# A change to a kernel

A Trainium2 kernel in raw Bass. Each change is traced through the code before it is run; then its result is given, and at the end why.

## The inputs

From the reference program:

~~~python
D_MODEL = 1024
BATCH = 1
SEQ = 256
DEPTH = 2
N_MIXERS = 2
N_MLSTM_LAYERS = (DEPTH + N_MIXERS - 1) // N_MIXERS
N_ATTN_LAYERS = DEPTH // N_MIXERS
MLSTM_HEADS = 4
MLSTM_QK_DIM = D_MODEL // (2 * MLSTM_HEADS)
MLSTM_V_DIM = D_MODEL // MLSTM_HEADS
MLSTM_CHUNK = 128
MLSTM_N_GATES = 4 * MLSTM_HEADS
MLSTM_IN_WIDTH = 2 * MLSTM_HEADS * MLSTM_QK_DIM + 2 * D_MODEL + MLSTM_N_GATES
FGATE_BIAS_LO = 3.0
FGATE_BIAS_HI = 6.0
ATTN_HEAD_DIM = 64
ATTN_Q_HEADS = D_MODEL // ATTN_HEAD_DIM
ATTN_KV_HEADS = 4
ATTN_GROUP = ATTN_Q_HEADS // ATTN_KV_HEADS
WINDOW = 128
ATTN_BLOCK = 128
ATTN_IN_WIDTH = (ATTN_Q_HEADS + 2 * ATTN_KV_HEADS) * ATTN_HEAD_DIM
ROPE_THETA = 10000.0
D_FF = -(-(8 * D_MODEL) // (3 * 256)) * 256
EPS = 1e-6
DEPTH_2 = 1
N_META = 16
BLOCK_Q = 128
RMS_EPS = 1e-6
MLA_HEADS = 16
MLA_Q_RANK = 256
MLA_KV_RANK = 128
MLA_NOPE_DIM = 64
MLA_ROPE_DIM = 32
MLA_V_DIM = 64
MLA_WIDTH = MLA_HEADS * MLA_V_DIM
FOX_HEADS = 16
FOX_HEAD_DIM = 64
def setup_inputs(seed=0):
    out = dict(first_inputs(seed))
    for name, value in second_inputs(seed + 1).items():
        if name != "x":
            out[name + "_2"] = value
    return out
def setup_inputs(seed=0):
    import zlib
    import numpy as np
    out = dict(_drawn_inputs(seed))
    spreads = {}
    factors = {'mlstm_norm_w': 3.129, 'attn_sink': 40.634, 'norm_ffn_w': 3.12}
    for name, (base, spread) in spreads.items():
        noise = np.random.default_rng([zlib.crc32(name.encode()), seed]).standard_normal(out[name].shape)
        drawn = base * np.exp(spread * noise) if base else spread * noise
        out[name] = __import__('jax').numpy.asarray(drawn.astype(out[name].dtype))
    for name, factor in factors.items():
        out[name] = (out[name] * factor).astype(out[name].dtype)
    return out
~~~

## The kernel

This version passes the check below. Parts that the changes do not touch are left out, as marked.

~~~python
from contextlib import ExitStack
import numpy as np
import concourse.bass as bass
from concourse import mybir
from concourse.alu_op_type import AluOpType as ALU
F32 = mybir.dt.float32
F32R = mybir.dt.float32r
I32 = mybir.dt.int32
ACT = mybir.ActivationFunctionType
AX = mybir.AxisListType.X
P = 128
R = 2
S = P * R
M = 16
L = M + S
D = 1024
KT = D // P
# ... lines 18 to 23 left out
NH = 16
FB = 11
TWO_PI = 2.0 * np.pi
C_MQ, C_MK, C_MV, C_MO, C_MOUT = 0, 1, 2, 4, 6
C_FFN = (8, 24)
C_AKV, C_AQ, C_AOUT = 19, 20, 22
C_C0, C_FK, C_FQ, C_FV, C_ZM, C_GA, C_BRM, C_ZF, C_GB, C_BRF, C_OUT = 35, 36, 38, 40, 42, 43, 46, 48, 49, 52, 54
N_CHUNKS = 56
STRIDE = {"zm": 2, "ga": 2, "zf": 3, "gb": 1}
U_GATES, U_DOWN, U_K, U_V, U_Q = 0, (1, 23), 45, 46, 47
# ... lines 34 to 36 left out
for _name, _n in (("norm_mix0", 8), ("norm_mix1", 8), ("norm_ffn0", 8), ("norm_ffn1", 8), ("mlstm_norm", 8),
                  ("pre_norm", 8), ("norm_final", 8), ("q_norm", 2), ("kv_norm", 1), ("b_gate", 4), ("fox_b", 1), ("inv_freq", 1),
# ... lines 39 to 41 left out
N_PC = _at
L0_CONST = 2 * P + H0 * P
L1_CONST = R * S
# ... lines 45 to 50 stand in the diff
RIDERS += [[("fq", 2 * n), ("fq", 2 * n + 1)] for n in range(4)]
RIDERS += token_major("fv", ts=(0, 1, 2)) + token_major("zm", (0,)) + token_major("ga", (0,))
RIDERS += token_major("zm", (1,)) + token_major("ga", (1,)) + token_major("brm") + token_major("zf", (0,)) + token_major("gb") + token_major("zf", (1,))
# ... lines 54 to 78 left out
USE = acc_plan()
# ... lines 80 to 82 left out
ST_TILES = {"x0": 8, "m_out": 8, "f0": 8, "x1": 8, "a_out": 8, "f1": 8, "u": 8, "cqkv": 3, "o_mla": 8, "o_fox": 8, "mixed": 8}
# ... lines 84 to 101 left out
ST = {}
_at = 0
for _name, _n in ST_TILES.items():
    ST[_name] = _at
# ... lines 106 to 108 left out
def two_blocks(nc, w_main, w_side, params, rows, c_l0, c_l1, c_b2, ident_d, x_d, meta_d, pos_d, out_d):
    ctx = ExitStack()
    with ctx:
# ... lines 112 to 115 left out
        bank = [ctx.enter_context(nc.psum_tensor(f"bank{i}", [P, 512], F32)) for i in range(8)]
# ... lines 117 to 127 left out
        x_hi = sb("x_hi", [P, KT, L], F32R)
        x_lo = sb("x_lo", [P, KT, L], F32R)
# ... lines 130 to 133 left out
        stat = sb("stat", [P, 32])
        small = sb("small", [P, 42])
        ffn_nat = sb("ffn_nat", [P, 2, R, 256])
        zero_r = g_hi[:, 512:512 + P]
        arena = sb("arena", [P, 17232])
        def ar(off, *shape):
            n = int(np.prod(shape))
            v = arena[:, off:off + n]
            names = "abcd"[:len(shape)]
            if len(shape) == 1:
                return v
            return v.rearrange(f"p ({' '.join(names)}) -> p {' '.join(names)}", **dict(zip(names[1:], shape[1:])))
        def pcol(name, k=0, n=1):
            return par[:, PC[name] + k:PC[name] + k + n]
# ... lines 148 to 151 left out
        cst_h = g_hi[:, :].rearrange("p (k t) -> p k t", k=3)
        cst_l = g_lo[:, :].rearrange("p (k t) -> p k t", k=3)
        XN = ar(4224, R, D)
# ... lines 155 to 171 left out
        cosT, sinT, a_o = ar(14720, S), ar(14976, S), ar(6272, R, D)
        a_sw, a_tmp, ang = ar(8320, 2, S), ar(8832, 2, S), ar(9344, 3, S)
        pos_i = ar(11648, S).bitcast(I32)
        a_sm, a_pt = ar(10112, 2, R, S), ar(11136, 4, P)
        fkT, fqT, f_v, f_vm = ar(0, 8, L), ar(2176, 8, S), s_raw[:, :, :], ar(6272, D)
        kT, v_m, v_mm = ar(7296, NH, L), ar(11648, R, D), ar(13696, D)
        o_fox, y_mix = ar(7296, R, D), ar(9344, R, D)
# ... lines 179 to 189 stand in the diff
        ncum = ffn_flat[0:NH, 512:512 + L]
        cum_hl, cum_sel = g_hi[:, 0:L], g_lo[:, 0:NH]
        r_row = ffn_nat[:, :, :, :].rearrange("p a r n -> p (a r n)")[:, 0:L]
        z_t = ffn_nat[:, :, :, :].rearrange("p a r n -> p a (r n)")
        row_g = ar(6272, D)
# ... lines 195 to 198 left out
        acc_ready = [sem("acc_ready0"), sem("acc_ready1")]
        acc_free = [sem("acc_free0"), sem("acc_free1")]
        tp_ready, st_hi_ok, st_lo_ok = sem("tp_ready"), sem("st_hi_ok"), sem("st_lo_ok")
        xn_ready = sem("xn_ready")
        h_ready, h_half = sem("h_ready"), sem("h_half")
# ... lines 204 to 206 left out
        hg_ok = sem("hg_ok")
        rs_ok, rb_ps = sem("rs_ok"), sem("rb_ps")
        ss_ok = sem("ss_ok")
        in_landed, meta_landed, c0_landed, c1_landed, c2_landed = (
            sem("in_landed"), sem("meta_landed"), sem("c0_landed"), sem("c1_landed"), sem("c2_landed"))
# ... lines 212 to 227 left out
        k_ok, vz_ok, cum_ok = sem("k_ok"), sem("vz_ok"), sem("cum_ok")
        f_ps, f1_ok, f2_ok, ncum_ok, kpe_ps, kp_ok, kr_ps = (
            sem(n) for n in ("f_ps", "f1_ok", "f2_ok", "ncum_ok", "kpe_ps", "kp_ok", "kr_ps"))
# ... lines 231 to 233 left out
        def _(sp):
# ... lines 235 to 256 left out
            def ffn(layer):
                c0, u0 = C_FFN[layer] + 2, U_DOWN[layer] + 2
# ... lines 259 to 276 left out
            for i, (r, part) in enumerate(OUT_PARTS):
                sp.wait_ge(z_ok, Z_GATED + i + 1)
                sp.dma_start(out_rows[:, r, part], XN[:, r, part]).then_inc(out_landed, 16)
            sp.wait_ge(out_landed, 16 * len(OUT_PARTS))
        @block.gpsimd
        def _(pool):
# ... lines 283 to 290 left out
            for hh in range(H0):
# ... lines 292 to 305 left out
                pool.tensor_scalar(og, og, 1.0, None, ALU.add).then_inc(og1_ok, 1)
            pool.wait_ge(h_ready, 1)
            pool.dma_start(hm[0:M, :], meta_d).then_inc(meta_landed, 16)
            pool.dma_start(a_mask, c_l1.rearrange("p (r s) -> p r s", r=R)).then_inc(c1_landed, 16)
            pool.dma_start(pos_i[:, :], pos_d.to_broadcast([P, S])).then_inc(pos_landed, 16)
            pool.wait_ge(h_ready, 3)
# ... lines 312 to 320 stand in the diff
        def _(pe):
            def mm3(out, ah, al, bh, bl, first, last):
                pe.matmul(out, ah, bh, start=first, stop=False)
# ... lines 324 to 346 left out
            def part_b(c, key, b, t0, k0=0, k1=KT):
                bank_ = acc_wait(key) if k0 == 0 else acc[USE[key] % 2]
                for k in range(k0, k1):
                    if k % 4 == 0:
                        pe.wait_ge(w_lo_ok, 2 * c + k // 4 + 1)
                    ins = mm3(bank_[:, 0:L - t0], w_hi[:, c % 2, k, b * P:(b + 1) * P], w_lo[:, c % 2, k, b * P:(b + 1) * P],
                              x_hi[:, k, t0:L], x_lo[:, k, t0:L], k == 0, k == KT - 1)
                if k1 == KT:
                    done(ins, key)
# ... lines 356 to 358 left out
            def to_stationary(name, src, sem_, value, meta=None, ks=None):
                if sem_ is not None:
                    pe.wait_ge(sem_, value)
                for k in range(ST_TILES[name]) if ks is None else ks:
                    n = ST[name] + k
                    if n >= 2:
                        pe.wait_ge(st_lo_ok, n if tp_bank(n) is tp_bank(n - 1) else n - 1)
                    b = tp_bank(n)
                    if meta is not None:
                        pe.transpose(b[:, 0:M], meta(k), ident[0:M, 0:M])
                    for r in range(R):
                        ins = pe.transpose(b[:, M + r * P:M + (r + 1) * P], src(r, k), ident[:, :])
                    ins.then_inc(tp_ready, 1)
# ... lines 372 to 384 left out
            def st_wait(name, k=None):
                pe.wait_ge(st_lo_ok, ST[name] + (ST_TILES[name] if k is None else k + 1))
# ... lines 387 to 397 left out
            def rows_ready(value):
                return {0: lambda: pe.wait_ge(xn_ready, value)}
# ... lines 400 to 480 left out
            def ffn(layer, mixer):
                name, c0, u0 = f"ffn{layer}", C_FFN[layer], U_DOWN[layer]
                n0 = USE[(name, 0, 0)]
                def up(f, j, transposes):
                    slot = (c0 + j) % 2
                    for r in range(R):
                        b_ = (n0 + r) % 2
                        pe.wait_ge(acc_free[b_], (n0 + r) // 2 + f)
                        for k in range(KT):
                            if r == 0 and k % 4 == 0:
                                pe.wait_ge(w_lo_ok, 2 * (c0 + f) + k // 4 + 1)
# ... lines 492 to 505 left out
                def down(f, first=False, final=False):
                    pe.wait_ge(g_lo_ok, FB * layer + f + 1)
# ... lines 508 to 532 left out
                for k in range(KT):
# ... lines 534 to 536 left out
                    st_wait(f"f{layer}", k)
# ... lines 538 to 541 left out
                    if k % 4 == 0:
                        pe.wait_ge(w_lo_ok, 2 * c0 + k // 4 + 1)
# ... lines 544 to 557 left out
            streamed("x1", residual_rows, {0: lambda: pe.wait_ge(h_half, 1), 4: lambda: pe.wait_ge(h_ready, 2)},
                     [tiles_a(C_AKV, ("av", r), r, 256, 512) for r in range(R)])
            part_b(C_AKV, ("ak", 0), 0, M)
            pe.wait_ge(rs_ok, 2)
# ... lines 562 to 616 left out
            def tile_c0(i, t):
                return lambda k: part_a(C_C0, ("c0", i), t, k, k + 1, n1=KC0)
            pe.wait_ge(um_lo, 1)
            streamed("u", residual_rows, {0: lambda: pe.wait_ge(h_half, 2), 4: lambda: pe.wait_ge(h_ready, 4)},
                     [tile_c0(0, 2), tile_c0(1, 0)])
            part_a(C_C0, ("c0", 2), 1, 0, KT, n1=KC0)
            pe.wait_ge(ru_ok, 1)
# ... lines 624 to 631 stand in the diff
                ins = pe.transpose(bank[4][0:NH, a:a + n], cn[0:n, t, 448:464], ident[0:n, 0:n])
            ins.then_inc(f_ps, 1)
# ... lines 634 to 645 stand in the diff
                pe.wait_ge(s_lo_ok, U_K + 1)
                sl = U_K % 2
                done(mm3(b[:, 0:L], s_hi[:, sl, p * P:(p + 1) * P], s_lo[:, sl, p * P:(p + 1) * P],
                         cst_h[:, 2, :], cst_l[:, 2, :], True, True), ("uk", p))
# ... lines 650 to 737 left out
            pe.wait_ge(k_ok, 1)
# ... lines 739 to 791 left out
        def _(act):
            def split_main(c, slot):
                for g in range(2):
                    act.wait_ge(w_landed[g], 16 * c + 16)
                    act.activation(w_hi[:, slot, 4 * g:4 * g + 4, :], w_raw[:, g, :, :], ACT.Copy).then_inc(w_hi_ok, 1)
            def split_side(u, after=None):
                act.wait_ge(s_landed[u % 2], 16 * (u // 2 + 1))
                if after is not None:
                    act.wait_ge(acc_ready[USE[after] % 2], USE[after] // 2 + 1)
                act.activation(s_hi[:, u % 2, :], s_raw[:, u % 2, :], ACT.Copy).then_inc(s_hi_ok, 1)
# ... lines 802 to 805 left out
            def freed(ins, key):
                ins.then_inc(acc_free[USE[key] % 2], 1)
                if key in LAST and [key] not in RIDERS and LAST[key] + 2 < N_CHUNKS:
                    split_main(LAST[key] + 2, LAST[key] % 2)
# ... lines 810 to 812 left out
            def split_st(name, hi, scale=None, a=M, ks=None, after=None):
                for k in range(ST_TILES[name]) if ks is None else ks:
                    n = ST[name] + k
                    act.wait_ge(tp_ready, n + 1)
                    if after is not None and k == 0:
                        act.wait_ge(*after)
                    sc = 1.0 if scale is None else scale(k)
                    act.activation(hi(k), tp_bank(n)[:, a:L], ACT.Copy, scale=sc).then_inc(st_hi_ok, 1)
            def sums(name, src, after, value, scratch=XN):
                act.wait_ge(after, value)
                for r in range(R):
                    ins = act.activation(scratch[:, r, :], src[:, r, :], ACT.Square, accum_out=stat[:, r:r + 1])
                ins.then_inc(ss_ok, 1)
            def x_tile(t, a=M):
                return lambda k: t[:, k, a:L]
# ... lines 828 to 835 left out
            def split_half(c, slot, g):
                act.wait_ge(w_landed[g], 16 * c + 16)
                act.activation(w_hi[:, slot, 4 * g:4 * g + 4, :], w_raw[:, g, :, :], ACT.Copy).then_inc(w_hi_ok, 1)
# ... lines 839 to 858 left out
            for b in range(4):
                carry(mkT[:, b, :], ("mk", b), S)
                if b == 1:
# ... lines 862 to 864 left out
                    act.activation(row_b[0:H0, :, :], row_b[0:H0, :, :], ACT.Ln, bias=1.0).then_inc(fe_ok, 1)
            for c in range(2):
                for r in range(R):
                    if c == 0:
                        carry(v_aug[:, r, 0:2, 0:DV], ("mv", c, r))
                        act.wait_ge(kn_ps, r + 1)
                        act.activation(m_kn[:, r, :, :], bank[4][:, :].rearrange("p (a b) -> p a b", a=H0), ACT.Copy).then_inc(kn_ok, 1)
# ... lines 872 to 878 left out
            act.activation(mcol[:, 16:40], bank[5][:, 16:40], ACT.Exp).then_inc(mc_ok, 1)
            def squares(hh):
                act.wait_ge(n_done, 2 * hh + 2)
                for r in range(R):
                    ins = act.activation(m_sq[:, 4 * r + hh, :], XN[:, r, hh * DV:(hh + 1) * DV], ACT.Square,
                                         accum_out=stat[:, 4 * (hh // 2) + 2 * r + hh % 2:4 * (hh // 2) + 2 * r + hh % 2 + 1])
                if hh % 2:
                    ins.then_inc(ss_ok, 1)
            for hh in range(H0):
# ... lines 888 to 890 left out
                act.activation(m_ei[:, :, :], bank[2][:, 0:2 * P], ACT.Exp).then_inc(ei_ok, 1)
# ... lines 892 to 904 left out
                for d in range(2):
# ... lines 906 to 909 left out
                    act.activation(m_c[:, d, :], bank[5][:, 0:VW], ACT.Copy).then_inc(c_ok, 1)
                for r in range(R):
                    n = 4 * hh + 2 * r
                    act.wait_ge(rd_ok, 2 * hh + r + 1)
                    act.activation(XN[:, r, hh * DV:(hh + 1) * DV], n_bank[2 * r][:, 0:DV], ACT.Copy,
                                   scale=small[:, 2:3]).then_inc(hf_ok, 1)
# ... lines 916 to 918 left out
            def mixer_out(name, c, ffn_st, gain):
# ... lines 920 to 923 left out
                scale = lambda k: pcol(gain, k)
# ... lines 925 to 928 left out
            def ffn(layer, after):
                c0, u0, n0 = C_FFN[layer], U_DOWN[layer], USE[(f"ffn{layer}", 0, 0)]
                def gate(f):
                    for r in range(R):
                        act.wait_ge(acc_ready[(n0 + r) % 2], (n0 + r) // 2 + f + 1)
                        act.activation(ffn_nat[:, 0, r, :], acc[(n0 + r) % 2][:, 0:256], ACT.Silu,
                                       scale=stat[:, 24 + r:25 + r]).then_inc(silu_ok, 1)
                def turned(f):
                    act.wait_ge(g_tp, FB * layer + f + 1)
                    act.activation(ffh, bank[2][:, :], ACT.Copy).then_inc(g_hi_ok, 1)
                def block_(f, j, last=False):
                    turned(f - 1)
# ... lines 941 to 946 stand in the diff
                        act.wait_ge(s_landed[slot], 16 * (f + (u0 + s) // 2 + 1))
                        act.activation(s_hi[:, slot, :], s_raw[:, slot, :], ACT.Copy).then_inc(s_hi_ok, 1)
                act.wait_ge(rs_ok, 1 + 2 * layer)
                gate(0)
                split_main(c0 + 2, c0 % 2)
                with act.Fori(0, (FB - 1) // 2 - 1) as i:
                    block_(2 * i + 1, 1)
                    block_(2 * i + 2, 2)
                if layer == 0:
                    act.wait_ge(ang_ok, 1)
                    act.activation(sinT, ang[:, 0, :], ACT.Sin)
                    act.activation(cosT, ang[:, 1, :], ACT.Sin).then_inc(tab_ok, 1)
# ... lines 959 to 971 stand in the diff
                if i >= 2:
                    act.wait_ge(rot_ok, i - 1)
                for q in range(4):
                    ins = act.activation(a_sw[32 * (q ^ 1):32 * (q ^ 1) + 32, i % 2, :], b[32 * q:32 * q + 32, 0:S], ACT.Copy)
                ins.then_inc(sw_ok, 1)
                if key in LAST:
                    split_main(LAST[key] + 2, LAST[key] % 2)
# ... lines 979 to 988 left out
            act.activation(um[0:M, :], hm[0:M, :], ACT.Square, accum_out=stat[0:M, 0:1]).then_inc(ss_ok, 1)
# ... lines 990 to 993 left out
            def exps(n, tiles, s0, sink=None):
                act.wait_ge(nm_ok, n + 1)
                for r in range(R):
                    ins = act.activation(tiles(r), tiles(r), ACT.Exp, bias=small[:, s0 + 2 + r:s0 + 3 + r],
                                         accum_out=small[:, s0 + 4 + r:s0 + 5 + r])
# ... lines 999 to 1001 left out
            for n in range(-1, NH):
# ... lines 1003 to 1005 left out
                if n == 3:
                    act.wait_ge(um_g, 1)
                    act.activation(x_hi[:, :, 0:M], m_tmp, ACT.Copy).then_inc(um_hi, 1)
# ... lines 1009 to 1013 left out
                if n >= 0:
                    act.wait_ge(pt_ps, n + 1)
                    if n:
                        act.wait_ge(o_ps, n)
                    act.activation(a_pt[:, :, :], bank[5][:, :].rearrange("p (a b) -> p a b", a=4), ACT.Copy).then_inc(pt_ok, 1)
# ... lines 1019 to 1071 stand in the diff
                    i = ZN[key]
                    if i >= 2:
                        act.wait_ge(z_ok, z_count(i - 2))
                    act.activation(z_t[:, i % 2, :], b[:, :], ACT.Tanh,
                                   scale=half_u[:, key[2]:key[2] + 1]).then_inc(th_ok, 1)
                    if key in LAST and [key] not in RIDERS and LAST[key] + 2 < N_CHUNKS:
                        split_main(LAST[key] + 2, LAST[key] % 2)
                    return
                out = y_mix if key[0] == "ga" else XN
                freed(act.activation(out[:, key[2], key[1] * CH:(key[1] + 1) * CH], b[:, :], ACT.Tanh,
                                     scale=half_u[:, key[2]:key[2] + 1]), key)
# ... lines 1083 to 1085 left out
            def rider(key):
# ... lines 1087 to 1090 left out
                elif kind == "fv":
# ... lines 1092 to 1094 left out
                    if key[2] == 0:
                        act.wait_ge(vz_ok, 2)
# ... lines 1097 to 1108 left out
            def meta_turned(n):
                act.wait_ge(pt_ps, n + 1)
                act.wait_ge(o_ps, n)
                act.activation(pt[:, 384:640], bank[6][:, 0:2 * P], ACT.Copy).then_inc(ptm_ok, 1)
# ... lines 1113 to 1116 left out
            for n in range(2 * NH):
# ... lines 1118 to 1123 left out
                if n in MLA_TURNS:
                    split_st("o_mla", lambda k: y_hi[:, k, :], ks=MLA_TURNS[n])
                if n in FOX_TURNS:
                    split_st("o_fox", lambda k: y_hi[:, k, :], ks=FOX_TURNS[n])
                if keys:
                    rider(keys[-1])
# ... lines 1130 to 1135 stand in the diff
            split_st("o_fox", lambda k: y_hi[:, k, :], ks=(6, 7))
            for i, key in enumerate(TAIL_KEYS):
                if i == len(TAIL_KEYS) - 1:
                    split_st("mixed", x_tile(x_hi), lambda k: 0.5, ks=(0, 1))
                rider(key)
            acc_in(TAIL_KEYS[-1])
            split_both("mixed", lambda k: 0.5, C_OUT + 1, (C_OUT + 1) % 2, first=2)
            for c in range(2):
                for r in range(R):
# ... lines 1145 to 1147 left out
                    ins = act.activation(out_sq, o_fox[:, r, half], ACT.Square,
                                         accum_out=stat[:, 2 + 2 * r + c:3 + 2 * r + c])
                    if c == 1:
                        ins.then_inc(ss_ok, 1)
        @block.vector
        def _(dve):
            def rest_main(c, slot):
                for g in range(2):
                    dve.wait_ge(w_hi_ok, 2 * c + g + 1)
                    dve.tensor_tensor(w_lo[:, slot, 4 * g:4 * g + 4, :], w_raw[:, g, :, :],
                                      w_hi[:, slot, 4 * g:4 * g + 4, :], ALU.subtract).then_inc(w_lo_ok, 1)
            def rest_side(u):
                dve.wait_ge(s_hi_ok, u + 1)
                dve.tensor_tensor(s_lo[:, u % 2, :], s_raw[:, u % 2, :], s_hi[:, u % 2, :], ALU.subtract).then_inc(s_lo_ok, 1)
# ... lines 1162 to 1168 left out
            def rest_st(name, hi, lo, scale=None, a=M, ks=None):
                for k in range(ST_TILES[name]) if ks is None else ks:
                    n = ST[name] + k
                    dve.wait_ge(st_hi_ok, n + 1)
                    src = tp_bank(n)[:, a:L]
                    if scale is None:
                        ins = dve.tensor_tensor(lo(k), src, hi(k), ALU.subtract)
                    else:
                        ins = dve.scalar_tensor_tensor(out=lo(k), in0=src, scalar=scale(k), in1=hi(k),
                                                       op0=ALU.mult, op1=ALU.subtract)
                    ins.then_inc(st_lo_ok, 1)
            def rstd(name, parts, rows=P, first=0):
                i, n = RMS[name], sum(w for w, _ in parts)
                dve.wait_ge(ss_ok, i + 1)
                at = 0
                for w, width in parts:
                    dve.tensor_scalar(stat[0:rows, 8 + at:8 + at + w], stat[0:rows, first + at:first + at + w], 1.0 / width, EPS, ALU.mult, ALU.add)
                    at += w
                x, y, t = stat[0:rows, 8:8 + n], stat[0:rows, 16:16 + n], stat[0:rows, first:first + n]
                dve.drain()
                dve.tensor_scalar(y.bitcast(I32), x.bitcast(I32), -0.5, float(0x5F3759DF), ALU.mult, ALU.add)
                dve.tensor_scalar(x, x, -0.5, None, ALU.mult)
                for step in range(3):
                    dve.drain()
                    dve.tensor_tensor(t, y, y, ALU.mult)
                    dve.drain()
                    dve.tensor_tensor(t, t, x, ALU.mult)
                    dve.drain()
                    dve.scalar_tensor_tensor(out=y if step < 2 else stat[0:rows, 24:24 + n], in0=t, scalar=1.5, in1=y,
                                             op0=ALU.add, op1=ALU.mult)
                dve.drain()
            def root_col(k):
                return stat[:, 24 + k:25 + k]
            def x_tile(t, a=M):
                return lambda k: t[:, k, a:L]
            def rest_second(c, slot):
                dve.wait_ge(w_hi_ok, 2 * c + 2)
                dve.tensor_tensor(w_lo[:, slot, 4:8, :], w_raw[:, 1, :, :], w_hi[:, slot, 4:8, :], ALU.subtract).then_inc(w_lo_ok, 1)
# ... lines 1207 to 1220 left out
            def rest_half(c, slot, g):
                dve.wait_ge(w_hi_ok, 2 * c + g + 1)
                dve.tensor_tensor(w_lo[:, slot, 4 * g:4 * g + 4, :], w_raw[:, g, :, :],
                                  w_hi[:, slot, 4 * g:4 * g + 4, :], ALU.subtract).then_inc(w_lo_ok, 1)
            dve.wait_ge(in_landed, 48)
            rstd("x0", [(R, D)])
            scaled_rows(h).then_inc(xn_ready, 1)
# ... lines 1228 to 1285 left out
            def normed(pair):
# ... lines 1287 to 1295 left out
                ins.then_inc(xn_ready, 1)
            dve.wait_ge(c0_landed, 16)
            dve.wait_ge(mc_ok, 1)
            for hh in range(H0):
# ... lines 1300 to 1317 left out
                for r in range(R):
                    for d in range(2):
# ... lines 1320 to 1329 left out
                        if d == 0:
                            dve.reciprocal(small[:, 2:3], small[:, 1:2]).then_inc(rd_ok, 1)
                        else:
# ... lines 1333 to 1336 left out
                            dve.scalar_tensor_tensor(out=xs, in0=b[:, 0:DV], scalar=small[:, 3:4], in1=xs,
                                                     op0=ALU.mult, op1=ALU.add).then_inc(n_done, 1)
# ... lines 1339 to 1341 left out
            def mixer_out(name, ch, ffn_st, gain):
                for c in range(2):
                    for r in range(R):
# ... lines 1345 to 1347 left out
                        dve.tensor_tensor(hs, hs, b[:, :], ALU.add).then_inc(acc_free[USE[key] % 2], 1)
                        if (c, r) == (1, 1):
                            dve.drain().then_inc(h_ready, 1)
# ... lines 1351 to 1356 left out
                dve.drain().then_inc(rs_ok, 1)
# ... lines 1358 to 1384 left out
            def ffn(layer, after):
                c0, u0, n0 = C_FFN[layer], U_DOWN[layer], USE[(f"ffn{layer}", 0, 0)]
                def product(f):
                    for r in range(R):
                        b_ = (n0 + r) % 2
                        dve.wait_ge(silu_ok, 2 * FB * layer + 2 * f + r + 1)
                        dve.scalar_tensor_tensor(out=ffn_nat[:, 1, r, :], in0=acc[b_][:, 256:512], scalar=root_col(r),
                                                 in1=ffn_nat[:, 0, r, :], op0=ALU.mult, op1=ALU.mult).then_inc(acc_free[b_], 1)
                def turned(f):
                    dve.wait_ge(g_hi_ok, FB * layer + f + 1)
                    dve.tensor_tensor(ffl, bank[2][:, :].rearrange("p (k t) -> p k t", k=2), ffh,
                                      ALU.subtract).then_inc(g_lo_ok, 1)
                def block_(f, j, last=False):
                    turned(f - 1)
# ... lines 1399 to 1404 stand in the diff
                        dve.tensor_tensor(s_lo[:, slot, :], s_raw[:, slot, :], s_hi[:, slot, :],
                                          ALU.subtract).then_inc(s_lo_ok, 1)
                product(0)
                rest_main(c0 + 2, c0 % 2)
                if layer == 0:
                    angles()
                with dve.Fori(0, (FB - 1) // 2 - 1) as i:
                    block_(2 * i + 1, 1)
                    block_(2 * i + 2, 2)
# ... lines 1414 to 1419 stand in the diff
                        hs = h[:, r, cc * CH:(cc + 1) * CH]
                        ins = dve.tensor_tensor(hs, hs, bank[4 + 2 * r + cc][:, :], ALU.add)
# ... lines 1422 to 1431 stand in the diff
                dve.wait_ge(sw_ok, i + 1)
                dve.tensor_tensor(a_tmp[:, i % 2, :], acc[n % 2][:, 0:S], cosT, ALU.mult).then_inc(acc_free[n % 2], 1)
                dve.tensor_tensor(a_sw[:, i % 2, :], a_sw[:, i % 2, :], sinT, ALU.mult)
                dve.drain()
                dve.tensor_tensor(out, a_tmp[:, i % 2, :], a_sw[:, i % 2, :], ALU.add).then_inc(rot_ok, 1)
                after_key(key)
            def x1():
                rest_both("x1", lambda k: pcol("norm_mix1", k), C_AQ, C_AQ % 2, second=False)
                rstd("x1", [(R, D)])
                dve.drain().then_inc(rs_ok, 1)
# ... lines 1442 to 1457 left out
            dve.tensor_scalar(um[0:M, :], hm[0:M, :], stat[0:M, 24:25], None, ALU.mult).then_inc(um_ok, 1)
# ... lines 1459 to 1490 left out
            for n in range(-1, NH + 1):
# ... lines 1492 to 1497 left out
                if n == 3:
                    dve.wait_ge(um_ps, 1)
                    g = pcol("pre_norm", 0, KT)
                    dve.tensor_tensor(m_tmp, bank[6][:, 0:KT * M].rearrange("p (k t) -> p k t", k=KT),
                                      g.rearrange("p (k t) -> p k t", t=1).to_broadcast([P, KT, M]), ALU.mult).then_inc(um_g, 1)
                    dve.tensor_tensor(gain_u, g, pcol("norm_final", 0, KT), ALU.mult)
                    dve.wait_ge(um_hi, 1)
                    dve.tensor_tensor(x_lo[:, :, 0:M], m_tmp, x_hi[:, :, 0:M], ALU.subtract).then_inc(um_lo, 1)
                if n in AOUT_SPLITS:
                    rest_half(C_AOUT, C_AOUT % 2, AOUT_SPLITS.index(n))
# ... lines 1508 to 1510 left out
                    j = AQ_RIDERS.index(n)
                    rotated(6 + j, ("aq", 4 + j), aqT[:, 4 + j, :])
# ... lines 1513 to 1541 stand in the diff
            dve.drain()
            def keys_scaled(b):
                bk = acc_in(("fk", b))
                dve.tensor_tensor(fkT[:, b, :], bk[:, 0:L], r_row, ALU.mult).then_inc(acc_free[USE[("fk", b)] % 2], 1)
            def queries_scaled(b):
# ... lines 1547 to 1586 stand in the diff
                    dve.wait_ge(sc_ps, A2 + n - 1)
                dve.tensor_tensor(q_h[:, n % 2, :], b[:, 0:S], q_tab, ALU.mult).then_inc(acc_free[USE[("uq", n)] % 2], 1)
            def gate_rows():
                dve.tensor_copy(cum_hl[0:NH, :], ncum)
                dve.tensor_tensor(cum_sel, ident[:, 0:NH], ident[:, 64:64 + NH], ALU.add)
                dve.drain()
                dve.tensor_tensor(cum_hl[64:64 + NH, :], ncum, cum_hl[0:NH, :], ALU.subtract).then_inc(cum_ok, 1)
            def gate(key):
# ... lines 1595 to 1618 left out
                else:
                    dve.drain()
                    dve.tensor_tensor(y, y, g, ALU.add).then_inc(z_ok, 1)
# ... lines 1622 to 1625 left out
                       lambda r: b[:, 0:M + P] if r == 0 else b[:, M + P:416],
                       lambda r: c_mask[:, P:L] if r == 0 else c_mask)
            def head_out(n):
# ... lines 1629 to 1634 stand in the diff
                if n + 1 < 2 * NH:
# ... lines 1636 to 1642 stand in the diff
                    take[keys[0][0]](keys[0][1])
                if n:
                    head_out(n - 1)
                dve.wait_ge(pt_ps, A2 + n + 1)
                dve.tensor_copy(pt[:, 0:384], bank[5][:, 0:384]).then_inc(pt_ok, 1)
                if n in MLA_TURNS:
                    rest_st("o_mla", lambda k: y_hi[:, k, :], lambda k: y_lo[:, k, :], ks=MLA_TURNS[n])
                if n in FOX_TURNS:
                    rest_st("o_fox", lambda k: y_hi[:, k, :], lambda k: y_lo[:, k, :], ks=FOX_TURNS[n])
                if len(keys) == 2:
                    take[keys[1][0]](keys[1][1])
                elif keys:
                    gate(keys[-1])
                    after_key(keys[-1])
                for c, g in HALVES.get(n, ()):
# ... lines 1658 to 1663 stand in the diff
                out = o_fox[:, r, CH:D]
                dve.scalar_tensor_tensor(out=out, in0=z_t[:, r, :], scalar=half_u[:, r:r + 1], in1=out, op0=ALU.mult,
                                         op1=ALU.mult).then_inc(z_ok, 1)
            rest_half(C_BRF + 1, (C_BRF + 1) % 2, 0)
            rest_st("o_fox", lambda k: y_hi[:, k, :], lambda k: y_lo[:, k, :], ks=(4, 5))
            rest_half(C_BRF + 1, (C_BRF + 1) % 2, 1)
            rest_st("o_fox", lambda k: y_hi[:, k, :], lambda k: y_lo[:, k, :], ks=(6, 7))
# ... lines 1671 to 1677 left out
            for c in range(2):
                half = slice(c * CH, (c + 1) * CH)
                for r in range(R):
# ... lines 1681 to 1685 left out
                    dve.wait_ge(ss_ok, RMS[f"post{r}"] + 1)
# ... lines 1687 to 1689 left out
                    for rr, part in OUT_PARTS:
                        if rr == r:
                            dve.scalar_tensor_tensor(out=XN[:, r, part], in0=XN[:, r, part], scalar=root_col(0),
                                                     in1=h[:, r, part], op0=ALU.mult, op1=ALU.add).then_inc(z_ok, 1)
def k_tiles(w):
    return w.reshape(-1, P, w.shape[1]).transpose(1, 0, 2)
def main_chunks(i):
# ... lines 1697 to 1719 left out
    cq, ckv, kpe, zm, fq, fk, fv, fl, zf, ga, gb = seg
# ... lines 1721 to 1765 left out
def constants():
# ... lines 1767 to 1778 left out
    k_tab = np.zeros((P, L))
# ... lines 1780 to 1804 left out
~~~

## The check

Each version is built for the chip and then run in the instruction-level simulator with its race detector on. The run must end, and the outputs must be finite and agree with the reference within bounds. A version can fail by a data race, a semaphore race, a deadlock, NaN or inf, wrong values, a read of memory that it has not written, or a refusal by the build. The simulator fills memory that was never written with NaN and refuses most reads of bytes that still belong to an earlier tile.

## Change 1, to the kernel above

~~~diff
--- before.py
+++ after.py
@@ -45,6 +45,8 @@
 B2_CONST = L + S + L + P
 KC0 = 464
 FK_EARLY = 4
+EARLY = (1,)
+LOGS_AT = 2
 def token_major(name, cs=(0, 1), ts=(0, 1)):
     return [[(name, c, t)] for c in cs for t in ts]
 RIDERS = [[("fk", b), ("fk", b + 1)] for b in range(FK_EARLY, 8, 2)]
@@ -179,11 +181,11 @@
         q_h, sm, pt = ar(14720, 2, S), ar(15232, 2, 416), ar(16064, 640)
         b2c, b2k = ar(16704, L + S), ar(15232, L + P)
         c_mask, q_tab, k_tab, k_sum = b2c[:, 0:L], b2c[:, L:], b2k[:, 0:L], b2k[:, L:]
-        cn, cqn = ar(7296, 3, KC0), ar(7296 + 3 * KC0, 3, 384)
+        cn, cqn = ar(11648, 3, KC0), ar(11648 + 3 * KC0, 3, 384)
         out_sq = ar(11648, CH)
         hm, um, m_tmp = ar(11904, D), ar(12928, D), ar(3328, KT, M)
-        sq = ar(11648, R, D)
-        gain_u, scale_u, half_u = pcol("norm_mix0", 0, KT), small[:, 32:34], small[:, 34:36]
+        sq = ar(9840, D)
+        gain_u, scale_u, half_u, fin_u = pcol("norm_mix0", 0, KT), small[:, 32:34], small[:, 34:36], small[:, 36:38]
         kp, f_row = ar(2560, L), ar(2832, 4, L)
         o_mla = XN
         ffn_flat = ffn_nat[:, :, :, :].rearrange("p a r n -> p (a r n)")
@@ -312,9 +314,10 @@
             pool.dma_start(b2c, c_b2[:, 0:L + S]).then_inc(c2_landed, 16)
             pool.dma_start(b2k, c_b2[:, L + S:]).then_inc(c2_landed, 16)
             pool.dma_start(row_g, rows[0]).then_inc(rowg_landed[0], 16)
-            pool.memset(v_mm, 0.0).then_inc(vz_ok, 1)
             pool.wait_ge(hg_ok, R)
             pool.memset(f_vm, 0.0).then_inc(vz_ok, 1)
+            pool.wait_ge(tp_ready, ST["cqkv"] + ST_TILES["cqkv"])
+            pool.memset(v_mm, 0.0).then_inc(vz_ok, 1)
             pool.wait_ge(o_ok, 3 * NH)
             pool.dma_start(row_g, rows[1]).then_inc(rowg_landed[1], 16)
         @block.tensor
@@ -624,8 +627,7 @@
             for r in range(R):
                 ins = pe.transpose(bank[6][:, r * P:(r + 1) * P], scale_u[:, r:r + 1].to_broadcast([P, P]), ident[:, :])
             ins.then_inc(ru_ps, 1)
-            for b in range(2):
-                part_b(C_FK, ("fk", b), b, 0)
+            part_b(C_FK, ("fk", 0), 0, 0)
             evacuated(("c0", 1), ("c0", 2))
             pe.wait_ge(c2_landed, 32)
             for t, a, n in ((0, 0, M), (1, M, P), (2, M + P, P)):
@@ -634,12 +636,17 @@
             for t, a, n in ((0, 0, M), (1, M, P), (2, M + P, P)):
                 ins = pe.transpose(bank[5][0:64, a:a + n], cn[0:n, t, 384:448], ident[0:n, 0:n])
             ins.then_inc(kpe_ps, 1)
-            for b in range(2, FK_EARLY):
-                part_b(C_FK, ("fk", b), b, 0)
-            to_stationary("cqkv", lambda r, k: cqn[:, 1 + r, k * P:(k + 1) * P], xn_ready, 4,
-                          meta=lambda k: cqn[0:M, 0, k * P:(k + 1) * P])
+            part_b(C_FK, ("fk", 1), 1, 0)
             pe.wait_ge(kp_ok, 1)
             pe.matmul(bank[6][:, 0:L], k_sum[0:64, :], kp[0:64, :], start=True, stop=True).then_inc(kr_ps, 1)
+            part_b(C_FK, ("fk", 2), 2, 0)
+            def cqkv_turn(*ks):
+                to_stationary("cqkv", lambda r, k: cqn[:, 1 + r, k * P:(k + 1) * P], xn_ready, 4,
+                              meta=lambda k: cqn[0:M, 0, k * P:(k + 1) * P], ks=ks)
+            cqkv_turn(0, 1)
+            part_b(C_FK, ("fk", 3), 3, 0, 0, KT // 2)
+            cqkv_turn(2)
+            part_b(C_FK, ("fk", 3), 3, 0, KT // 2, KT)
             st_wait("cqkv")
             for p in range(8):
                 b = acc_wait(("uk", p))
@@ -941,6 +948,8 @@
                     gate(f)
                     if not last:
                         split_main(c0 + f + 2, (c0 + j) % 2)
+                    elif layer in EARLY:
+                        split_half(c0 + FB + 1, c0 % 2, 0)
                     for s in range(2):
                         slot = (u0 + s) % 2
                         act.wait_ge(s_used, u0 + 2 * f + s - 2)
@@ -959,13 +968,13 @@
                 block_(FB - 2, 1)
                 block_(FB - 1, 2, last=True)
                 turned(FB - 1)
+                if layer in EARLY:
+                    split_half(c0 + FB + 1, c0 % 2, 1)
                 after()
-                if layer == 1:
-                    split_main(c0 + FB + 1, (c0 + 2) % 2)
-            def next_sides(layer):
+            def next_sides(layer, sides=(0, 1)):
                 u = U_DOWN[layer] + 2 * FB
                 act.wait_ge(s_used, u - 1)
-                for s in range(2):
+                for s in sides:
                     split_side(u + s)
             def swapped(i, key):
                 b = acc_in(key)
@@ -1019,53 +1028,62 @@
             split_both("a_out", None, C_AOUT + 1, (C_AOUT + 1) % 2)
             mixer_out("aout", C_AOUT, "f1", "norm_ffn1")
             def u_():
-                split_st("u", x_tile(x_hi), lambda k: gain_u[:, k:k + 1])
-                sums("fin", h, h_ready, 4, scratch=sq)
-                act.drain()
-                for r in range(R):
-                    act.wait_ge(hg_ok, r + 1)
-                    if r == 0:
-                        act.wait_ge(rs_ok, 4)
-                    ins = act.activation(sq[:, r, :], XN[:, r, :], ACT.Square, accum_out=stat[:, r:r + 1])
-                ins.then_inc(ss_ok, 1)
+                def square(row, col):
+                    act.drain()
+                    return act.activation(sq, row, ACT.Square, accum_out=stat[:, col:col + 1])
+                gains = lambda k: gain_u[:, k:k + 1]
+                split_st("u", x_tile(x_hi), gains, ks=range(4))
+                act.wait_ge(h_ready, 4)
+                square(h[:, 0, :], 0)
+                split_st("u", x_tile(x_hi), gains, ks=(4,))
+                square(h[:, 1, :], 1).then_inc(ss_ok, 1)
+                split_st("u", x_tile(x_hi), gains, ks=(5,))
+                next_sides(1, (0,))
+                split_st("u", x_tile(x_hi), gains, ks=(6,))
+                act.wait_ge(hg_ok, R)
+                square(XN[:, 0, :], 2)
+                split_st("u", x_tile(x_hi), gains, ks=(7,))
+                square(XN[:, 1, :], 3).then_inc(ss_ok, 1)
                 carry(cn[:, 0, :], ("c0", 0), KC0)
+                next_sides(1, (1,))
             ffn(1, u_)
             act.wait_ge(ru_ok, 1)
             for i in (1, 2):
                 carry(cn[:, i, :], ("c0", i), KC0, scale=scale_u[:, i - 1:i])
-                if i == 1:
-                    next_sides(1)
-            act.wait_ge(rs_ok, 5)
             act.drain()
             for i in range(3):
                 act.activation(cqn[:, i, 0:256], cn[:, i, 0:256], ACT.Square, accum_out=stat[:, i:i + 1])
                 ins = act.activation(cqn[:, i, 256:384], cn[:, i, 256:384], ACT.Square, accum_out=stat[:, 3 + i:4 + i])
             ins.then_inc(ss_ok, 1)
-            split_main(C_C0 + 2, C_C0 % 2)
+            act.activation(stat[:, 31:32], stat[:, 31:32], ACT.Exp, scale=0.0)
+            split_main(C_FK + 1, (C_FK + 1) % 2)
+            act.wait_ge(kr_ps, 1)
+            for a in range(0, NH, 4):
+                act.activation(kT[64:P, a:a + 4, :], bank[6][64:P, 0:L].rearrange("p (a l) -> p a l", a=1)
+                               .to_broadcast([64, 4, L]), ACT.Copy)
             split_st("cqkv", x_tile(cst_h, 0), lambda k: pcol("q_norm", k), a=0)
-            act.wait_ge(kr_ps, 1)
             for p in range(0, 8):
                 if USE[("uk", p)] % 2 == 0:
                     b = acc_in(("uk", p))
                     act.activation(kT[0:64, 2 * p, :], b[0:64, 0:L], ACT.Copy)
-                    freed(act.activation(kT[0:64, 2 * p + 1, :], b[64:P, 0:L], ACT.Copy), ("uk", p))
-                    a = 4 * (p // 2)
-                    ins = act.activation(kT[64:P, a:a + 4, :], bank[6][64:P, 0:L].rearrange("p (a l) -> p a l", a=1)
-                                         .to_broadcast([64, 4, L]), ACT.Copy)
-            ins.then_inc(k_ok, 1)
-            split_side(U_Q, after=("uk", 7))
-            act.wait_ge(f1_ok, 1)
-            act.activation(f_row[0:NH, 2, :], f_row[0:NH, 1, :], ACT.Exp, scale=-1.0)
-            act.drain()
-            act.activation(f_row[0:NH, 2, :], f_row[0:NH, 2, :], ACT.Ln, bias=1.0).then_inc(f2_ok, 1)
+                    ins = act.activation(kT[0:64, 2 * p + 1, :], b[64:P, 0:L], ACT.Copy)
+                    freed(ins, ("uk", p))
+            act.drain().then_inc(k_ok, 1)
             for i, t in enumerate((2, 0, 1)):
                 for cc in range(2):
                     if t == 2:
-                        act.wait_ge(vz_ok, 1)
+                        act.wait_ge(vz_ok, 2)
                         carry(v_mm[0:M, cc * CH:(cc + 1) * CH], ("uv", i, cc), rows=M)
                     else:
                         carry(v_m[:, t, cc * CH:(cc + 1) * CH], ("uv", i, cc))
+                if i == 0:
+                    split_side(U_Q, after=("uk", 7))
             split_side(U_Q + 1, after=("uv", 2, 1))
+            def forget_logs():
+                act.wait_ge(f1_ok, 1)
+                act.activation(f_row[0:NH, 2, :], f_row[0:NH, 1, :], ACT.Exp, scale=-1.0)
+                act.drain()
+                act.activation(f_row[0:NH, 2, :], f_row[0:NH, 2, :], ACT.Ln, bias=1.0).then_inc(f2_ok, 1)
             def gate_in(key):
                 b = acc_in(key)
                 if key in ZN:
@@ -1130,6 +1148,8 @@
                 turn_halves(n)
                 if n in (1, 5):
                     split_side(U_Q + 2 + n // 4, after=("uq", 3 + n // 4 * 4))
+                if n == LOGS_AT:
+                    forget_logs()
             split_half(C_BRF + 1, (C_BRF + 1) % 2, 0)
             split_st("o_fox", lambda k: y_hi[:, k, :], ks=(4, 5))
             split_half(C_BRF + 1, (C_BRF + 1) % 2, 1)
@@ -1399,6 +1419,8 @@
                     product(f)
                     if not last:
                         rest_main(c0 + f + 2, (c0 + j) % 2)
+                    elif layer in EARLY:
+                        rest_half(c0 + FB + 1, c0 % 2, 0)
                     for s in range(2):
                         slot = (u0 + s) % 2
                         dve.wait_ge(s_hi_ok, u0 + 2 * f + s + 1)
@@ -1414,6 +1436,8 @@
                 block_(FB - 2, 1)
                 block_(FB - 1, 2, last=True)
                 turned(FB - 1)
+                if layer in EARLY:
+                    rest_half(c0 + FB + 1, c0 % 2, 1)
                 for cc in range(2):
                     dve.wait_ge(s_used, u0 + 2 * FB - 2 + cc)
                     for r in range(R):
@@ -1422,10 +1446,8 @@
                     ins.then_inc(h_ready if cc else h_half, 1)
                 dve.drain()
                 after()
-                if layer == 1:
-                    rest_main(c0 + FB + 1, (c0 + 2) % 2)
-            def next_sides(layer):
-                for s in range(2):
+            def next_sides(layer, sides=(0, 1)):
+                for s in sides:
                     rest_side(U_DOWN[layer] + 2 * FB + s)
             def rotated(i, key, out):
                 n = USE[key]
@@ -1513,29 +1535,27 @@
             rest_both("a_out", None, C_AOUT + 1, (C_AOUT + 1) % 2)
             mixer_out("aout", C_AOUT, "f1", "norm_ffn1")
             def u_():
-                rest_st("u", x_tile(x_hi), x_tile(x_lo), lambda k: gain_u[:, k:k + 1], ks=range(4))
+                gains = lambda k: gain_u[:, k:k + 1]
+                rest_st("u", x_tile(x_hi), x_tile(x_lo), gains, ks=range(4))
                 dve.wait_ge(rowg_landed[0], 16)
                 for r in range(R):
                     dve.tensor_tensor(XN[:, r, :], h[:, r, :], row_g, ALU.mult).then_inc(hg_ok, 1)
-                    rest_st("u", x_tile(x_hi), x_tile(x_lo), lambda k: gain_u[:, k:k + 1], ks=range(4 + 2 * r, 6 + 2 * r))
+                    rest_st("u", x_tile(x_hi), x_tile(x_lo), gains, ks=(4 + r,))
+                next_sides(1, (0,))
+                rest_st("u", x_tile(x_hi), x_tile(x_lo), gains, ks=(6, 7))
                 rstd("fin", [(R, D)])
-                dve.tensor_copy(scale_u, stat[:, 24:26])
+                dve.tensor_copy(fin_u, stat[:, 24:26])
                 dve.tensor_tensor(half_u, stat[:, 24:26], stat[:, 24:26], ALU.mult)
-                dve.drain().then_inc(rs_ok, 1)
+                dve.drain()
                 dve.wait_ge(ss_ok, RMS["u"] + 1)
-                dve.tensor_tensor(stat[:, 0:R], stat[:, 0:R], half_u, ALU.mult)
-                dve.drain()
-                rstd("u", [(R, D)])
-                dve.tensor_copy(stat[:, 0:R], scale_u)
-                dve.drain()
-                dve.tensor_tensor(scale_u, scale_u, stat[:, 24:26], ALU.mult)
+                dve.tensor_tensor(stat[:, 2:4], stat[:, 2:4], half_u, ALU.mult)
+                dve.drain()
+                rstd("u", [(R, D)], first=2)
+                dve.tensor_tensor(scale_u, fin_u, stat[:, 24:26], ALU.mult)
                 dve.drain()
                 dve.tensor_scalar(half_u, scale_u, 0.5, None, ALU.mult).then_inc(ru_ok, 1)
+                next_sides(1, (1,))
             ffn(1, u_)
-            for r in range(R):
-                dve.tensor_scalar(h[:, r, :], XN[:, r, :], stat[:, r:r + 1], None, ALU.mult)
-            dve.drain().then_inc(rs_ok, 1)
-            next_sides(1)
             dve.memset(r_row[:, 0:M], 1.0)
             dve.wait_ge(ru_ps, 1)
             dve.tensor_copy(r_row[:, M:L], bank[6][:, 0:S])
@@ -1547,40 +1567,42 @@
                 bk = acc_in(("fq", b))
                 dve.scalar_tensor_tensor(out=fqT[:, b, :], in0=bk[:, 0:S], scalar=HD ** -0.5, in1=r_row[:, M:L],
                                          op0=ALU.mult, op1=ALU.mult).then_inc(acc_free[USE[("fq", b)] % 2], 1)
-            for b in range(2):
-                keys_scaled(b)
+            keys_scaled(0)
+            dve.wait_ge(kpe_ps, 1)
+            dve.wait_ge(c2_landed, 32)
+            dve.tensor_tensor(kp[0:64, :], bank[5][0:64, 0:L], k_tab[0:64, :], ALU.mult).then_inc(kp_ok, 1)
             rstd("cqkv", [(3, 256), (3, 128)])
             for i in range(3):
                 dve.tensor_scalar(cqn[:, i, 0:256], cn[:, i, 0:256], root_col(i), None, ALU.mult)
                 ins = dve.tensor_scalar(cqn[:, i, 256:384], cn[:, i, 256:384], root_col(3 + i), None, ALU.mult)
             ins.then_inc(xn_ready, 1)
+            keys_scaled(1)
+            rest_half(C_FK + 1, (C_FK + 1) % 2, 0)
+            keys_scaled(2)
+            rest_st("cqkv", x_tile(cst_h, 0), x_tile(cst_l, 0), lambda k: pcol("q_norm", k), a=0)
             dve.wait_ge(f_ps, 1)
             fr = [f_row[0:NH, i, :] for i in range(4)]
             dve.tensor_scalar(fr[0], bank[4][0:NH, 0:L], par[0:NH, PC["fox_b"]:PC["fox_b"] + 1], None, ALU.add)
+            keys_scaled(3)
             dve.drain()
             dve.scalar_tensor_tensor(out=fr[1], in0=fr[0], scalar=-1.0, in1=fr[0], op0=ALU.mult, op1=ALU.max).then_inc(f1_ok, 1)
-            dve.memset(fr[3], 1.0)
-            dve.wait_ge(kpe_ps, 1)
-            dve.wait_ge(c2_landed, 32)
-            dve.tensor_tensor(kp[0:64, :], bank[5][0:64, 0:L], k_tab[0:64, :], ALU.mult).then_inc(kp_ok, 1)
-            for b in range(2, FK_EARLY):
-                keys_scaled(b)
-            rest_st("cqkv", x_tile(cst_h, 0), x_tile(cst_l, 0), lambda k: pcol("q_norm", k), a=0)
             for p in range(8):
                 if USE[("uk", p)] % 2 == 1:
                     b = acc_in(("uk", p))
                     dve.tensor_copy(kT[0:64, 2 * p, :], b[0:64, 0:L])
                     dve.tensor_copy(kT[0:64, 2 * p + 1, :], b[64:P, 0:L]).then_inc(acc_free[USE[("uk", p)] % 2], 1)
             rest_side(U_Q)
-            rest_main(C_C0 + 2, C_C0 % 2)
-            dve.wait_ge(f2_ok, 1)
-            dve.drain()
-            dve.scalar_tensor_tensor(out=fr[1], in0=fr[0], scalar=0.0, in1=fr[2], op0=ALU.min, op1=ALU.subtract)
-            dve.drain()
-            dve.tensor_tensor_scan(fr[2], fr[3], fr[1], 0.0, ALU.mult, ALU.add)
-            dve.drain()
-            dve.tensor_scalar(ncum, fr[2], -1.0, None, ALU.mult).then_inc(ncum_ok, 1)
-            rest_side(U_Q + 1)
+            rest_half(C_FK + 1, (C_FK + 1) % 2, 1)
+            def forget_sums():
+                dve.memset(fr[3], 1.0)
+                dve.wait_ge(f2_ok, 1)
+                dve.drain()
+                dve.scalar_tensor_tensor(out=fr[1], in0=fr[0], scalar=0.0, in1=fr[2], op0=ALU.min, op1=ALU.subtract)
+                dve.drain()
+                dve.tensor_tensor_scan(fr[2], fr[3], fr[1], 0.0, ALU.mult, ALU.add)
+                dve.drain()
+                dve.tensor_scalar(ncum, fr[2], -1.0, None, ALU.mult)
+                dve.drain()
             def query(n):
                 b = acc_in(("uq", n))
                 if n >= 2:
@@ -1629,6 +1651,7 @@
                 attended(A2 + n, (o_mla if n < NH else o_fox)[:, :, n % NH * HD:(n % NH + 1) * HD])
             for n in range(3):
                 query(n)
+            rest_side(U_Q + 1)
             head_masked(0)
             for n in range(2 * NH):
                 keys = RIDERS[n]
@@ -1636,7 +1659,8 @@
                     head_masked(n + 1)
                 if n + 3 < NH:
                     query(n + 3)
-                if n + 3 == NH - 1:
+                if n == LOGS_AT + 2:
+                    forget_sums()
                     gate_rows()
                 take = {"fk": keys_scaled, "fq": queries_scaled}
                 if len(keys) == 2:
@@ -1658,6 +1682,10 @@
                     rest_half(c, c % 2, g)
                 if n in (1, 5):
                     rest_side(U_Q + 2 + n // 4)
+                if n == 0:
+                    for r in range(R):
+                        dve.tensor_scalar(h[:, r, :], XN[:, r, :], fin_u[:, r:r + 1], None, ALU.mult)
+                    dve.drain()
             head_out(2 * NH - 1)
             dve.drain()
             for r in range(R):
~~~

### Trace

1. Hunks in order.
 - Constants: `EARLY = (1,)`, `LOGS_AT = 2`.
 - Arena: `cn`, `cqn` move from 7296 to 11648; `sq` becomes one row at 9840; `fin_u` is `small[:, 36:38]`.
 - Pool: the `v_mm` memset moves behind `f_vm` and behind `tp_ready`.
 - PE: the `fk` parts, the `cqkv` turns and the `kr_ps` matmul are reordered.
 - ACT and DVE `ffn`: chunk `c0 + FB + 1` is split in halves earlier; `next_sides` takes a list.
 - ACT: `u_` is interleaved; `kT` rows 64:128 are copied early; `k_ok` moves to a drain; the logarithms move to `forget_logs`, head 2.
 - DVE: `u_`, the `cqkv` steps and the scaling of `h` are reordered; the scan, before the head loop until now, becomes `forget_sums`, run at head 4 with `gate_rows`, which moves there from head 12; `ncum_ok` loses its increment.

2. Arena moves. `cn` has 3 * 464 = 1392 columns, 11648 to 13040; `cqn` has 1152, 13040 to 14192. `kT` is 7296 + 16 * 272 = 11648, so it now ends where `cn` begins, and the early `kT[64:P, ...]` copies miss `cn`. `v_m` (11648 to 13696) and `v_mm` (13696 to 14720) do overlap `cn` and `cqn`. The memset waits `pool.wait_ge(tp_ready, ST["cqkv"] + ST_TILES["cqkv"])`, so all three turns of `cqn` have completed. ACT's carries into `v_m` follow its `cqkv` evacuations, which wait on the same transposes. This closes for `cqn`. For `cn`, the `f_ps` and `kpe_ps` transposes precede those turns on PE, and the Trainium skill's TensorE page says matmuls start and complete in program order.

3. `vz_ok`. The order is now `f_vm` (1), `v_mm` (2). The `uv` reader of `v_mm` waits for 2, and the `fv` access to `f_vm` also waits for 2. Both are covered.

4. `fin_u` and `stat`. `rstd("u", ..., first=2)` reads `stat[:, 2:4]`, written by ACT's `square(XN[:, 0, :], 2)` and `square(XN[:, 1, :], 3)`, behind `RMS["u"] + 1`. `t` is then columns 2:4, `x` 8:10 and `y` 16:18, all disjoint. `fin_u` is written before the drains and read by `scale_u` and, at head 0, by the scaling of `h`. `small` has 42 columns, so 36:38 fits. `stat` has 32, so the dummy `Exp` on 31:32 is in bounds; with scale 0.0 its input must be finite, and its result has no printed reader.

5. `sq` at 9840 to 10864 is one row used four times, with `act.drain()` before each square. The accumulators differ. This closes.

6. `kr_ps`. PE waits `kp_ok`; DVE now produces it after `keys_scaled(0)` and before `rstd("cqkv")`. PE has issued `("fk", 0)`, the two groups of transposes and `("fk", 1)` by then, which needs nothing later from DVE on the printed lines. No cycle appears.

7. `forget_logs` at head 2. ACT waits `f1_ok`, incremented before the `uk` copies on DVE. ACT increments `f2_ok`, and DVE waits for it at head 4. No cycle here. `ncum_ok` has no waiter on printed lines; the left-out lines cannot be judged.

8. Who else owns the bytes of `f_row` between its first write and head 4? `kp, f_row = ar(2560, L), ar(2832, 4, L)`: row 0 is 2832 to 3104, row 1 3104 to 3376, row 2 3376 to 3648, row 3 3648 to 3920. The neighbouring line gives `fqT = ar(2176, 8, S)`: tile `b` is 2176 + 256b. Tile 2 is 2688 to 2944, tile 3 2944 to 3200, tile 4 3200 to 3456. The two buffers overlap on partitions 0 to 15.

9. When is `fqT` written? `RIDERS` starts with `("fk", 4), ("fk", 5)` at n = 0 and `("fk", 6), ("fk", 7)` at n = 1. Then come `fq` pairs: 0,1 at n = 2; 2,3 at n = 3; 4,5 at n = 4; 6,7 at n = 5. DVE takes them through `take = {"fk": keys_scaled, "fq": queries_scaled}`, and `queries_scaled(b)` writes `fqT[:, b, :]` on all partitions.
 In the old order the scan ended before the head loop, and `ncum` lay in `ffn_flat[0:NH, 512:784]`, clear of `fqT`. In the new order, at n = 3, tile 2 overwrites row 0 columns 2832 to 2944, and tile 3 the remaining 2944 to 3104 plus 3104 to 3200 of row 1.

10. At n = 4 `forget_sums` computes `fr[1] = min(fr[0], 0) - fr[2]` from `fr[0]`. Every column of `fr[0]` now holds scaled forget-attention queries instead of gate logits. The same engine wrote them one trip earlier and nothing restores them. The scan and `ncum` therefore come out wrong. The result also lands on `fqT`: `fr[1]` overwrites tile 3 columns 3104 to 3200 on partitions 0 to 15 after its only write, so one pair of heads' queries is damaged too. Later tiles (4 to 6) are written after the scan.

11. Second place: `gate_rows` at head 4. `cum_hl` is `g_hi[:, 0:L]`, the bytes of `cst_h[:, 0, :]`. The splits with `q_norm` and `uk`'s use of tile 2 make tiles 0 and 1 the query latents. The old guard `n + 3 == NH - 1` placed the write after `query(15)`, the last. At n = 4 only `query(7)` has been evacuated, and heads 8 to 15 remain. With two accumulator banks PE cannot have computed most of those, so their `uq` products read `cum_hl` on partitions 0 to 15 and 64 to 79. The `uq` loop is left out; the printed tiles allow no other source.

12. Are these races as well? `uq` 8 waits for a bank freed either by `fq` 4, after `gate_rows`, or by `query(7)`, before it; the plan is left out. In the first case the read is ordered and merely wrong. Similarly ACT's `Exp` of row 1 at head 2 against the write of tile 3 at head 3: DVE's second rider follows `pt_ps` of head 3, which needs that head's exponentials, and their place in ACT's loop is left out. A race is possible in both, yet not proved.

13. Finiteness. The clobbering data are finite products and sums, so no NaN source is seen. Forecast: steps 10 and 11 give wrong values on every schedule. The main alternative is the race detector reporting an unordered access from step 12 first.

Verdict before the run: it gives wrong values (chance of passing: 3 in 100).

### Result

The version failed with a data race.

~~~text
RaceCondition: Single-core race (core 0)
WRITE(arena) without proper synchronization with prior op READ(arena) which is Activation instruction #520, but this WRITE is only synchronized with Activation instructions through #519.
Prior Instruction I-5898 : ACT Activation wait:S[f1_ok]>=1 out=[dt.float32@arena_set+3376:[[17232, 16], [1, 272]]] in=[dt.float32@arena_set+3104:[[17232, 16], [1, 272]], 0, -1, 0] func=ActivationFunctionType.Exp 
Current Instruction I-7657 : DVE TensorScalarPtr wait:S[acc_ready0]>=59 out=[dt.float32@arena_set+2944:[[17232, 128], [1, 256]]] in=[dt.float32@bank0_set:[[512, 128], [1, 256]], 0.125, dt.float32@ffn_nat_set+16:[[1024, 128], [1, 256]]] op0=AluOpType.mult reverse0=False op1=AluOpType.mult reverse1=False apply_transpose=False is_tensor_scalar_addr=False is_scalar_tensor_tensor=True is_tensor_tensor_scan=False negate_second_output=False  update:S[acc_free0]++1
~~~

## Trying a fix

Step 12 found it: the Exp reads row 1 at 3104 while DVE's `("fq", 3)` writes 2944 to 3200, unordered. Step 10's wrong scan follows. The logs and scan must precede `("fq", 2)`; step 11's early `gate_rows` needs its place after `query(15)` back.

~~~diff
--- before.py
+++ after.py
@@ -47,5 +47,5 @@
 FK_EARLY = 4
 EARLY = (1,)
-LOGS_AT = 2
+LOGS_AT = 0
 def token_major(name, cs=(0, 1), ts=(0, 1)):
     return [[(name, c, t)] for c in cs for t in ts]
@@ -1662,4 +1662,5 @@
                 if n == LOGS_AT + 2:
                     forget_sums()
+                if n + 3 == NH - 1:
                     gate_rows()
                 take = {"fk": keys_scaled, "fq": queries_scaled}
~~~

ACT now takes the logarithms at head 0, and DVE waits for `f2_ok` and scans at head 2, one head before `fqT` tiles 2 and 3 are written. `ncum` stays apart from `r_row` until `gate_rows` at head 12, as before the change. The two-head distance between logs and scan is kept, so a deadlock is unlikely. The left-out attention loop, or a left-out waiter of `ncum_ok`, could still hide a second fault. Chance of passing: 83 in 100.

The patched version passed the check.

The run confirms that the patched version passes, not which hunk was needed; it was not run on a chip. The patch cures the fault: `f2_ok` is awaited before `("fq", 2)` and `("fq", 3)`. It gives up the logarithms at head 2 and `gate_rows` at head 4. "Step 10's wrong scan follows" is inexact: the overwrite of `fr[0]` by tiles 2 and 3 causes it, and it would happen even if the reported write came after the Exp. That `gate_rows` "needs its place" back rests on the left-out `uq` loop.

## Why change 1 failed

Two views on the same bytes, `f_row` and `fqT`, need the last use of the first to be ordered before the first overlapping write of the second. The completion signal of the logarithms is `f2_ok`. In the failing version DVE waits for it only in `forget_sums()`, in trip 4, after both `fq` writes of trip 3. In the original kernel the logarithms and the scan ended before the head loop.

The race is open on a chip too. The Trainium skill's architecture page says that engines run in parallel and synchronize only through semaphores. The values would be wrong too, since tiles 2 and 3 overwrite `fr[0]` before trip 4 uses it (not run).

The trace in hindsight. Step 12 met the reported pair and left it open: "A race is possible in both, yet not proved." It leaned on "`pt_ps` of head 3, which needs that head's exponentials", which orders the write after those exponentials but not after a `forget_logs()` issued behind them. The print pointed to that order: `forget_logs()` is the last thing in ACT's trip, DVE's `head_masked(n + 1)` prepares head 3 already in trip 2, and the one printed wait on `f2_ok` stands in trip 4. The place of the exponentials in ACT's loop is left out.

Step 13 then ranked wrong values first, although the detector stops at the access, before any output is compared.

Steps 8 to 10 found the overlap and the lost `fr[0]`. "one pair of heads' queries" in step 10 is too wide: with `FOX_HEAD_DIM = 64`, partitions 0 to 15 likely hold part of one head. Step 3 calls the `uv` access to `v_mm` a reader, but `carry(v_mm[0:M, ...])` writes it, so the wait keeps that write behind the memset; the step's conclusion stands. Step 11's second fault, the `g_hi` overwrite, was not run alone; the patched version has neither it nor the lost logits.

To carry over. When a computation moves later into a pipelined loop, list every buffer that overlaps its scratch and check that each writer of the second use is ordered after the moved reader. On the same engine, as on DVE or ACT here, the writer must stand behind it with a wait or an explicit drain between them; on another engine it must wait for a signal ordered after the reader, its own or a later one, not for a stage issued ahead of it.
